# A change to a kernel

A Trainium2 kernel in raw Bass. Each change is traced through the code before it is run; then its result is given, and at the end why.

## The inputs

From the reference program:

~~~python
D_MODEL = 1024
BATCH = 1
SEQ = 512
DEPTH = 2
N_MIXERS = 2
Q_BLOCK = 128
NORM_EPS = 1e-6
FOX_HEADS = 16
FOX_HEAD_DIM = D_MODEL // FOX_HEADS
FOX_WIDTH = FOX_HEADS * FOX_HEAD_DIM
MLA_HEADS = 16
MLA_NOPE_DIM = 64
MLA_ROPE_DIM = 32
MLA_V_DIM = 64
MLA_Q_RANK = 384
MLA_KV_RANK = 256
ROPE_BASE = 10000.0
D_FF = 2816
CONV_WIDTH = 3
N_FOX_LAYERS = (DEPTH + 1) // 2
N_MLA_LAYERS = DEPTH // 2
kernel_name = 'hybrid_fox_mla_convffn_adaln'
_drawn_inputs = setup_inputs
def setup_inputs(seed: int = 0) -> dict:
    key = jax.random.key(seed)
    ks = jax.random.split(key, 20)
    D = D_MODEL
    nrm = jax.random.normal
    f32 = jnp.float32
    x = nrm(ks[0], (BATCH, SEQ, D), f32)
    c = nrm(ks[1], (BATCH, D), f32)
    ada_w = nrm(ks[2], (DEPTH, 2, D, 3 * D), f32) * D ** -0.5
    ada_b = 0.02 * nrm(ks[3], (DEPTH, 2, 3 * D), f32)
    fox_w_in = nrm(ks[4], (N_FOX_LAYERS, D, 3 * FOX_WIDTH + FOX_HEADS), f32) * D ** -0.5
    fox_w_in = fox_w_in.at[..., 3 * FOX_WIDTH:].multiply(0.1)
    fox_b_f = jnp.linspace(2.0, 6.0, FOX_HEADS, dtype=f32)[None, :] + 0.1 * nrm(ks[5], (N_FOX_LAYERS, FOX_HEADS), f32)
    fox_w_o = nrm(ks[6], (N_FOX_LAYERS, FOX_WIDTH, D), f32) * FOX_WIDTH ** -0.5
    mla_w_a = nrm(ks[7], (N_MLA_LAYERS, D, MLA_Q_RANK + MLA_KV_RANK + MLA_ROPE_DIM), f32) * D ** -0.5
    mla_g_q = 1.0 + 0.02 * nrm(ks[8], (N_MLA_LAYERS, MLA_Q_RANK), f32)
    mla_g_kv = 1.0 + 0.02 * nrm(ks[9], (N_MLA_LAYERS, MLA_KV_RANK), f32)
    mla_w_uq = nrm(ks[10], (N_MLA_LAYERS, MLA_Q_RANK, MLA_HEADS * (MLA_NOPE_DIM + MLA_ROPE_DIM)), f32) * MLA_Q_RANK ** -0.5
    mla_w_ukv = nrm(ks[11], (N_MLA_LAYERS, MLA_KV_RANK, MLA_HEADS * (MLA_NOPE_DIM + MLA_V_DIM)), f32) * MLA_KV_RANK ** -0.5
    mla_w_o = nrm(ks[12], (N_MLA_LAYERS, MLA_HEADS * MLA_V_DIM, D), f32) * (MLA_HEADS * MLA_V_DIM) ** -0.5
    ffn_w_in = nrm(ks[13], (DEPTH, D, 2 * D_FF), f32) * D ** -0.5
    ffn_conv_w = nrm(ks[14], (DEPTH, CONV_WIDTH, 2 * D_FF), f32) * CONV_WIDTH ** -0.5
    ffn_conv_b = 0.02 * nrm(ks[15], (DEPTH, 2 * D_FF), f32)
    ffn_w_out = nrm(ks[16], (DEPTH, D_FF, D), f32) * D_FF ** -0.5
    final_g = 1.0 + 0.02 * nrm(ks[17], (D,), f32)
    return {'x': x, 'c': c, 'ada_w': ada_w, 'ada_b': ada_b,
            'fox_w_in': fox_w_in, 'fox_b_f': fox_b_f, 'fox_w_o': fox_w_o,
            'mla_w_a': mla_w_a, 'mla_g_q': mla_g_q, 'mla_g_kv': mla_g_kv,
            'mla_w_uq': mla_w_uq, 'mla_w_ukv': mla_w_ukv, 'mla_w_o': mla_w_o,
            'ffn_w_in': ffn_w_in, 'ffn_conv_w': ffn_conv_w, 'ffn_conv_b': ffn_conv_b,
            'ffn_w_out': ffn_w_out, 'final_g': final_g}
def setup_inputs(seed=0):
    import zlib
    import numpy as np
    out = dict(_drawn_inputs(seed))
    spreads = {}
    factors = {'mla_g_q': 8.0, 'mla_g_kv': 8.0, 'ffn_conv_b': 3.645, 'final_g': 2.886}
    for name, (base, spread) in spreads.items():
        noise = np.random.default_rng([zlib.crc32(name.encode()), seed]).standard_normal(out[name].shape)
        drawn = base * np.exp(spread * noise) if base else spread * noise
        out[name] = jnp.asarray(drawn.astype(out[name].dtype))
    for name, factor in factors.items():
        out[name] = (out[name] * factor).astype(out[name].dtype)
    return out
~~~

## The kernel

This version passes the check below. Parts that the changes do not touch are left out, as marked.

~~~python
from contextlib import ExitStack
import numpy as np
import concourse.bass as bass
from concourse import mybir
F32 = mybir.dt.float32
F32R = mybir.dt.float32r
BF16 = mybir.dt.bfloat16
ALU = mybir.AluOpType
ACT = mybir.ActivationFunctionType
AX = mybir.AxisListType
P = 128
D = 1024
DT = D // P
S = 512
QB = S // P
HEADS = 16
HD = 64
PAIRS = HEADS // 2
ROPE = 32
MQ = HD + ROPE
QR, KVR = 384, 256
QRT, KVRT = QR // P, KVR // P
FF = 2816
FFT = FF // P
DOWN_K = (8, 7, 7)
SUBS = 4
MODT = 3 * DT
EPS = 1e-6
# ... lines 29 to 36 stand in the diff
C_MA = C_DOWN0 + 3 * DT
C_KR = C_MA + QRT + KVRT
C_MLA = C_KR + 1
C_MLAO = C_MLA + 2 * HEADS
# ... lines 41 to 43 left out
C_UP, C_DOWN = (C_UP0, C_UP1), (C_DOWN0, C_DOWN1)
T_F = 0
T_FOX = 1
T_FOXO = T_FOX + 3 * PAIRS
# ... lines 48 to 55 left out
T_UP, T_DOWN = (T_UP0, T_UP1), (T_DOWN0, T_DOWN1)
U_FOX, U_MLA = 0, HEADS * QB
FOX_TR = 2 * QB + 1
MLA_TR = QB + 1
R_FOX = 0
R_MLA = R_FOX + FOX_TR * PAIRS
# ... lines 62 to 67 left out
SQ_END = [sum(SSQ_TILES[:n + 1]) for n in range(len(SSQ_TILES))]
AW = 2 * D
# ... lines 70 to 75 stand in the diff
UP_TILES = A_LOADS + DT // 2
NORM2_ADA = UP_ADA + UP_TILES
NORM5_ADA = NORM2_ADA + DT // 2
# ... lines 79 to 85 stand in the diff
V_GQ = V_GF + DT
V_GKV = V_GQ + QRT
V_ROWS = V_GKV + KVRT
def chunk_k(n):
    if C_MLA <= n < C_MLAO:
        return QRT if (n - C_MLA) % 2 == 0 else KVRT
    for base in C_DOWN:
        if base <= n < base + 3 * DT:
# ... lines 94 to 101 stand in the diff
def slot_count(n):
    return 16 * sum(slot_loads(c) for c in range(n % 2, n + 1, 2))
def build(nc, x, c, ada_w, ada_b, fox_w_in, fox_b_f, fox_w_o, mla_w_a, mla_g_q, mla_g_kv,
          mla_w_uq, mla_w_ukv, mla_w_o, ffn_w_in, ffn_conv_w, ffn_conv_b, ffn_w_out, final_g,
          rope, out):
    with ExitStack() as ctx:
        def sb(name, shape, dt):
            return ctx.enter_context(nc.sbuf_tensor(name, shape, dt))
# ... lines 110 to 116 stand in the diff
                soft = room
        hh = sb("hh", [P, DT, S], F32R)
        hl = sb("hl", [P, DT, S], F32R)
        gh = sb("gh", [P, FFT * S], F32R)
# ... lines 121 to 127 left out
        rows = sb("rows", [P, S + GW], F32)
# ... lines 129 to 131 left out
        ident = sb("ident", [P, P], F32)
# ... lines 133 to 136 left out
        cols = sb("cols", [P, V_ROWS], F32)
        conv = sb("conv", [P, 2, 4, 2 * FFT], F32)
        mod = sb("mod", [P, SUBS, MODT], F32)
        csil = sb("csil", [P, DT], F32)
# ... lines 141 to 146 stand in the diff
        rsum = sb("rsum", [P, 8], F32)
        rinv = sb("rinv", [P, 8], F32)
        def bank(name):
            return ctx.enter_context(nc.psum_tensor(name, [P, S], F32))
        PJ = [bank(f"pj{i}") for i in range(2)]
        SC = [bank(f"sc{i}") for i in range(2)]
        TR = [bank(f"tr{i}") for i in range(2)]
        OV = [bank(f"ov{i}") for i in range(2)]
# ... lines 155 to 164 left out
        def pt32(h, b):
            o, step = (b * P, S) if h == 0 else ((QB - b) * S, S + P)
            return soft[:, o:o + step * (b + 1)].rearrange("p (k s) -> p k s", s=step)[:, :, 0:P]
# ... lines 168 to 173 stand in the diff
            return soft[:, (6 + 2 * par) * S:(7 + 2 * par) * S]
        def tr_half(bk):
            return TR[bk][:, 0:QB * HD].rearrange("p (k d) -> p k d", d=HD)
# ... lines 177 to 193 left out
        hpre = [tmp[:, 2 + i, :] for i in range(2)]
# ... lines 195 to 210 left out
        mm = sem("mm")
# ... lines 212 to 214 left out
        conv_in = sem("conv_in")
        rest_in = sem("rest_in")
        consts = sem("consts")
# ... lines 218 to 220 left out
        x_in = [sem(f"x_in{i}") for i in range(QB)]
        x_t = sem("x_t")
# ... lines 223 to 233 stand in the diff
        gate_ok = sem("gate_ok")
        ada_cols = sem("ada_cols")
        mod_pre = sem("mod_pre")
        mod_ok = sem("mod_ok")
# ... lines 238 to 245 left out
        pre = sem("pre")
        h_hi = sem("h_hi")
        h_lo = sem("h_lo")
# ... lines 249 to 275 left out
        out_s = sem("out_s")
# ... lines 277 to 286 stand in the diff
        block = ctx.enter_context(nc.Block())
# ... lines 288 to 290 left out
        def _(sp):
            vec = stage[:, 0, :]
            for src, r0, n in ((c.rearrange("b (t q) -> (b t) q", q=P), V_C, DT),
# ... lines 294 to 297 left out
                sp.dma_start(vec[r0:r0 + n, :], src).then_inc(vec_in, 16)
            for t in range(QB):
                sp.dma_start(xs[t], x[0, t * P:(t + 1) * P, :]).then_inc(x_in[t], 16)
            def slot_free(n):
                if not isinstance(n, int) or n >= 2:
                    sp.wait_ge(w_hi, n - 1)
                    sp.wait_ge(w_lo, n - 1)
# ... lines 305 to 336 stand in the diff
                    k0 = (g - DT) * GK * P
                    to = ada_w_sb[:, n % 2, :].rearrange("p (t n) -> p t n", n=D)
                    src = w[k0:k0 + GK * P, 2 * D:3 * D].rearrange("(t p) n -> p t n", p=P)
                sp.dma_start(to, src).then_inc(ada_in[n % 2], 16)
# ... lines 341 to 351 stand in the diff
                        slot_free(i * 2 + (base + j))
                        load(base + j, DT, src[:, bass.ds(i * (2 * P) + j * P, P)])
            def mlp(l):
# ... lines 355 to 373 left out
                with sp.Fori(0, DT // 2) as i:
                    for j in range(6):
                        k0 = sum(DOWN_K[:j % 3]) * P
                        kt = DOWN_K[j % 3]
                        slot_free(i * 6 + (C_DOWN[l] + j))
                        load(C_DOWN[l] + j, kt,
                             ffn_w_out[l][k0:k0 + kt * P, bass.ds(i * (2 * P) + (j // 3) * P, P)])
# ... lines 381 to 389 stand in the diff
                c0 = QR + j * P if j < KVRT else (j - KVRT) * P
                slot_free(C_MA + j)
                load(C_MA + j, DT, mla_w_a[0][:, c0:c0 + P])
# ... lines 393 to 417 left out
        def _(pool):
# ... lines 419 to 440 left out
            for row0 in (HD, MQ):
                pool.tensor_copy(k32(1)[row0:row0 + ROPE, :], k32(0)[HD:MQ, :]).then_inc(kr_twin, 1)
        @block.scalar
        def _(act):
            def split(n0, i=0, per=0):
                kt = chunk_k(n0)
                n = i * per + n0
                act.wait_ge(raw_in[n0 % 2], landed(n0, i, per))
                if per or n0 >= 2:
                    act.wait_ge(mm, n - 1)
                act.activation(wh[:, n0 % 2, 0:kt, :], raw[:, n0 % 2, 0:kt, :], ACT.Copy).then_inc(w_hi, 1)
            def norm(n):
                act.activation(early[:, n:n + 1], eps[:, 0:1], ACT.Sqrt)
# ... lines 454 to 464 stand in the diff
            act.activation(csil[:, :], cols[:, V_C:V_C + DT], ACT.Silu).then_inc(sil, 1)
            for t in range(QB):
                for f in range(2):
                    act.wait_ge(x_t, 2 * t + f + 1)
                    act.activation(xT[:, 4 * f:4 * f + 4, t * P:(t + 1) * P], SC[f][:, :], ACT.Copy
                                   ).then_inc(x_e, 1)
            act.wait_ge(x_e, 2 * QB)
            for kt in range(DT):
# ... lines 473 to 489 stand in the diff
            act.activation(fga[4], fga[3], ACT.Ln, bias=ones[0:HEADS, 0:1]).then_inc(fg_a, 1)
            def fox_q(n, par):
                act.wait_ge(mm, n + 1)
                act.activation(q_tile(gh, par), PJ[pbank(0, par)][:, :], ACT.Copy, scale=FOX_SCALE
                               ).then_inc(ev_a, 1)
            def fox_k(n, par):
                act.wait_ge(mm, n + 1)
                act.activation(k_tile(gh, par), PJ[pbank(1, par)][:, :], ACT.Copy).then_inc(ev_a, 1)
            def fox_v(n, par):
# ... lines 499 to 518 stand in the diff
                act.activation(prob[u % 4][:, 0:nc_], SC[u % 2][:, 0:nc_], ACT.Exp,
                               bias=nmax[:, u % 8:u % 8 + 1], accum_out=rsum[:, u % 8:u % 8 + 1]
# ... lines 521 to 525 left out
            def pair_take(t, done=0):
                act.wait_ge(pv, t * 2 + (2 * done + 2))
                act.activation(tile(gh, t), OV[0][:, :], ACT.Copy).then_inc(o_hi, 1)
            def fox_step(i, w, fill, nxt):
# ... lines 530 to 534 left out
                        exp(s, i * 16 + (U_FOX + s), d)
# ... lines 536 to 543 stand in the diff
                    split_after(n0 - 1, i, 6, nxt)
# ... lines 545 to 551 left out
            def split_after(n0, i, per, nxt):
                act.wait_ge(mm, i * per + (n0 + 1))
                if nxt is None:
                    split(n0 + 2, i, per)
                else:
# ... lines 557 to 568 stand in the diff
                    act.activation(ckv_tile(gh, j) if n == KVRT else hh[:, j, :],
                                   tmp[:, QRT + j if n == KVRT else j, :], ACT.Copy).then_inc(cn_hi, 1)
# ... lines 571 to 587 left out
            def mlp(l, norm_n):
                C, T = C_UP[l], T_UP[l]
# ... lines 590 to 614 left out
                C, T = C_DOWN[l], T_DOWN[l]
# ... lines 616 to 696 left out
            for f in range(2):
                for t in range(QB):
                    act.wait_ge(fin_t, QB * f + t + 1)
                    act.activation(xs[t][:, f * S:(f + 1) * S], SC[t % 2][:, :], ACT.Copy).then_inc(fin_e, 1)
        @block.vector
        def _(dve):
            def f32(ap):
                return ap.bitcast(F32)
            def split(n0, i=0, per=0):
                kt = chunk_k(n0)
                dve.wait_ge(w_hi, i * per + (n0 + 1))
                dve.tensor_tensor(wl[:, n0 % 2, 0:kt, :], raw[:, n0 % 2, 0:kt, :],
                                  f32(wh[:, n0 % 2, 0:kt, :]), ALU.subtract).then_inc(w_lo, 1)
            def split_after(n0, i, per, nxt):
                if nxt is None:
                    split(n0 + 2, i, per)
                elif nxt + n0 + 2 < C_END:
                    split(nxt + n0 + 2)
            def turned_cols(c0, n):
                return TR[0][:, c0:c0 + QB * n].rearrange("p (j q) -> p j q", q=QB)
# ... lines 717 to 727 stand in the diff
                dve.wait_ge(gate_cols, k + 1)
                dve.tensor_tensor(tiles(mod[:, k, 2 * DT:MODT], GT), turned_cols(2 * DT, GT),
                                  tiles(cols[:, V_B + MODT * k + 2 * DT:V_B + MODT * (k + 1)], GT), ALU.add
                                  ).then_inc(gate_ok, 1)
            def norm(n):
                dve.wait_ge(dev, n + 1)
                if n:
                    dve.wait_ge(diag_s, n)
                dve.reciprocal(stat[:, 1, :], stat[:, 0, :]).then_inc(rstd, 1)
                dve.wait_ge(rstd, n + 1)
                for b in range(QB):
# ... lines 739 to 746 stand in the diff
                    dve.scalar_tensor_tensor(out=hl[:, kt, :], in0=hpre[kt % 2], scalar=mod[:, k, kt:kt + 1],
# ... lines 748 to 753 stand in the diff
                                             scalar=mod[:, k, DT + kt:DT + kt + 1], in1=OV[1][:, :],
                                             op0=ALU.mult, op1=ALU.mult).then_inc(pre, 1)
                    if kt:
# ... lines 757 to 779 stand in the diff
            dve.wait_ge(fg_d, 3)
            dve.tensor_tensor_scan(fga[0], fga[5], fga[4], 0.0, ALU.mult, ALU.add).then_inc(fg_d, 1)
            dve.wait_ge(fg_d, 4)
            dve.wait_ge(pc, 11)
            dve.tensor_copy(cum[0:HEADS, :], fga[0]).then_inc(fg_d, 1)
            dve.wait_ge(fg_d, 5)
            dve.tensor_tensor(cum[32:32 + HEADS, :], fga[0], f32(cum[0:HEADS, :]), ALU.subtract).then_inc(fg_d, 1)
# ... lines 787 to 795 left out
            def fox_v(n_tile, par):
# ... lines 797 to 805 stand in the diff
                dve.tensor_reduce(nmax[:, u % 8:u % 8 + 1], SC[u % 2][:, 0:nc_], AX.X, ALU.max, negate=True
# ... lines 807 to 815 left out
            def pair_take(t, done=0):
                dve.wait_ge(o_hi, t + (done + 1))
                dve.tensor_tensor(tile(gl, t), OV[0][:, :], f32(tile(gh, t)), ALU.subtract).then_inc(o_lo, 1)
# ... lines 819 to 874 left out
            def mlp(l, k, norm_n):
                C, T = C_UP[l], T_UP[l]
# ... lines 877 to 909 left out
                C, T = C_DOWN[l], T_DOWN[l]
# ... lines 911 to 913 left out
                def down(i, nxt):
                    for j in range(6):
# ... lines 916 to 918 left out
                        if j % 3 == 2:
                            dve.wait_ge(mm, i * 6 + (C + j + 1))
# ... lines 921 to 923 left out
                dve.memset(ssq[:, :], 0.0).then_inc(ssq_s, 1)
# ... lines 925 to 930 stand in the diff
            norm(1)
            modulated(1, 1)
# ... lines 933 to 944 left out
            def latents_lo(n, done):
                first_ = QRT if n == KVRT else 0
                for j in range(n):
                    to, hi = (ckv_tile(gl, j), ckv_tile(gh, j)) if n == KVRT else (hl[:, j, :], hh[:, j, :])
                    dve.wait_ge(cn_hi, done + j + 1)
                    dve.tensor_tensor(to, tmp[:, first_ + j, :], f32(hi), ALU.subtract).then_inc(cn_lo, 1)
# ... lines 951 to 1030 left out
        def _(pe):
            def product(n0, i, per, j0, j1, rh, rl, bank_, start=True, stop=True):
                s = n0 % 2
                kts = chunk_k(n0)
                if j0 == 0:
                    pe.wait_ge(w_hi, i * per + (n0 + 1))
                    pe.wait_ge(w_lo, i * per + (n0 + 1))
                for j in range(j0, min(j1, 3 * kts)):
                    kt, term = divmod(j, 3)
                    ins = pe.matmul(bank_[:, :], (wl if term == 2 else wh)[:, s, kt, :],
                                    (rl if term == 1 else rh)(kt),
                                    start=start and j == 0, stop=stop and j == 3 * kts - 1)
                    if j == 3 * kts - 1:
                        ins.then_inc(mm, 1)
            def bank_free(tile_n):
                if not isinstance(tile_n, int) or tile_n >= 2:
                    pe.wait_ge(ev_a, tile_n - 1)
                    pe.wait_ge(ev_d, tile_n - 1)
# ... lines 1049 to 1052 left out
            def two_tiles(C, T, h0, lag=4):
                for kt in range(DT + lag):
                    if kt < DT:
                        if kt == 0:
                            bank_free(T)
                        pe.wait_ge(h_lo, h0 + kt + 1)
                        product(C, 0, 0, 3 * kt, 3 * kt + 3, h_h, h_l, PJ[T % 2])
                    if kt >= lag:
                        if kt == lag:
                            bank_free(T + 1)
                        product(C + 1, 0, 0, 3 * (kt - lag), 3 * (kt - lag) + 3, h_h, h_l, PJ[(T + 1) % 2])
            def norm(n, col):
                pe.wait_ge(ssq_s, SSQ_END[n])
                for b in range(QB):
                    ins = pe.matmul(OV[0][:, b:b + 1], ssq[:, b * P:(b + 1) * P], inv_n[:, col:col + 1],
                                    start=True, stop=True)
                ins.then_inc(mean, 1)
# ... lines 1070 to 1076 left out
            def spread(n):
                pe.wait_ge(diag_s, n + 1)
                pe.matmul(OV[1][:, :], ones[:, :], diag[:, :], start=True, stop=True).then_inc(rb, 1)
# ... lines 1080 to 1089 stand in the diff
                                        start=g == 0, stop=g == DT - 1)
                else:
# ... lines 1092 to 1098 stand in the diff
            def turn_row(row, n, c0):
                for j in range(n):
                    ins = pe.matmul(TR[0][:, c0 + QB * j:c0 + QB * (j + 1)], row[:, j * P:(j + 1) * P],
# ... lines 1102 to 1110 stand in the diff
                if k:
                    pe.wait_ge(gate_ok, k)
                turn_row(row_g, GT, 2 * DT).then_inc(gate_cols, 1)
            pe.wait_ge(consts, 6)
            pe.wait_ge(vec_in, 16 * 5)
            pe.transpose(TR[0][:, 0:V_ROWS], stage[0:V_ROWS, 0, :], ident[0:V_ROWS, 0:V_ROWS]).then_inc(cols_t, 1)
            for t in range(QB):
                pe.wait_ge(x_in[t], 16)
                for f in range(2):
                    if t:
                        pe.wait_ge(x_e, 2 * t + f - 1)
                    for q in range(4):
                        kt = 4 * f + q
# ... lines 1124 to 1143 stand in the diff
                    ins = pe.transpose(TR[1][:, j * 2 * FFT:(j + 1) * 2 * FFT],
# ... lines 1145 to 1167 stand in the diff
                nc_ = (b + 1) * P
                sc = SC[u % 2][:, 0:nc_]
# ... lines 1170 to 1191 left out
            def turn(u, unit, r, bk, h, b):
                pe.wait_ge(pn, unit + 1)
                for kb in range(b + 1):
                    ins = pe.transpose(TR[bk][:, kb * P:(kb + 1) * P] if h == 0 else
# ... lines 1196 to 1210 left out
            def pair_weighted(t, each, done_p=0, done_v=0):
                pe.wait_ge(p_out, t * 8 + (done_p + 8))
                pe.wait_ge(v_out, t * each + (done_v + each))
                for kb in range(QB):
                    for h in range(2):
                        o = pt_off(h, kb, kb)
                        ins = pe.matmul(OV[0][rows_of(h), kb * P:S],
                                        v32_half(h)[:, kb, :],
# ... lines 1219 to 1225 stand in the diff
                return tile(gl, kt)
            def out_fill(C, T, done, each, lo, hi):
                for n in range(lo, min(hi, EARLY[C])):
                    j, at = divmod(n, 3 * (DT - 1))
                    if at == 0:
                        bank_free(T + j)
                    if at % 3 == 0:
                        pe.wait_ge(o_lo, done + each * (at // 3 + 1))
# ... lines 1234 to 1243 left out
            def fox_step(i, w, fill, early):
# ... lines 1245 to 1250 left out
                    pair_scores(i * 16 + (U_FOX + 2 * w), i * 2 + j, j, d)
# ... lines 1252 to 1259 stand in the diff
                        fox_free(R + fox_turn(v))
# ... lines 1261 to 1269 stand in the diff
                if w < 8 and d == 1:
                    pe.wait_ge(ev_d, t0)
                    fox_free(R + (FOX_TR * j + 2))
                    for q in range(QB):
                        ins = pe.transpose(TR[FOX_TR * j % 2][:, q * P:(q + 1) * P],
                                           vT[:, q * P:(q + 1) * P], ident[:, :])
                    ins.then_inc(tr_r, 1)
# ... lines 1277 to 1281 left out
                fox_step(last, w, w < 4, 2 * (w - 4) if w >= 4 else None)
# ... lines 1283 to 1291 stand in the diff
                        bank_free(i * 2 + (T + j))
                        product(C + j, i, 2, 0, 3 * DT, g_h, g_l, PJ[(T + j) % 2])
            def mlp(l):
# ... lines 1295 to 1315 left out
                with pe.Fori(0, DT // 2) as i:
                    for j in range(6):
                        k0 = sum(DOWN_K[:j % 3])
                        if j % 3 == 0:
                            bank_free(i * 2 + (T_DOWN[l] + j // 3))
                        pe.wait_ge(g_lo, FFT * l + k0 + DOWN_K[j % 3])
# ... lines 1322 to 1327 stand in the diff
            mlp(0)
# ... lines 1329 to 1432 left out
~~~

## The check

Each version is built for the chip and then run in the instruction-level simulator with its race detector on. The run must end, and the outputs must be finite and agree with the reference within bounds. A version can fail by a data race, a semaphore race, a deadlock, NaN or inf, wrong values, a read of memory that it has not written, or a refusal by the build. The simulator fills memory that was never written with NaN and refuses most reads of bytes that still belong to an earlier tile. The race detector takes semaphore waits and drains, with what follows from them, as order. Queue order serves between TensorE's matmuls and transposes, except in the row-tile case below; on another engine it does not order a compute instruction's write after an earlier compute instruction's read, whatever the distance. It also counts as data races, when nothing orders them, two engines on one PSUM bank and 32-partition quadrant, reads included; two matmuls from different row tiles of one tiling mode into one bank and quadrant; and two Pool instructions in which different Q7 cores both read or both write the same 16 partitions, the cores being counted from each operand's start partition. A wait on an engine's compute instruction covers its earlier compute instructions. Most reads of SBUF or PSUM bytes last written under another tensor's name are refused, padding included.

## Change 1, to the kernel above

~~~diff
--- before.py
+++ after.py
@@ -29,8 +29,7 @@
 FOX_SCALE = float(HD) ** -0.5
 MLA_SCALE = float(MQ) ** -0.5
 MASKED = -1.0e30
-C_F = 0
-C_FOX = 1
+C_FOX = 0
 C_FOXO = C_FOX + 3 * PAIRS
 C_UP0 = C_FOXO + DT
 C_DOWN0 = C_UP0 + 2 * FFT
@@ -70,6 +69,10 @@
 GW = D // QB
 GT = GW // P
 GK = AW // D
+BLOCKS = 4
+BW = D // BLOCKS
+BT = BW // P
+GATE0 = DT // GK
 A_LOADS = DT + DT // GK
 NORM1_ADA = DT
 UP_ADA = A_LOADS
@@ -79,7 +82,11 @@
 AFTER_SCALE = {1: 2}
 AFTER_GATE = {0: 1, 2: 2}
 UP_FLAT = UP_TILES // 4
-LAST_FILL = (0, 4, 8, 10, 12, 14, 16, 18, 19, 20, 21)
+LAST_FILL = (0, 5, 9, 13, 17, 21, 26, 30, 34, 38, 42)
+FOX_ADA = {(0, 1): -4, (0, 2): -3, (0, 3): -2, (0, 4): -1,
+           (1, 1): 0, (1, 3): 1, (1, 5): 2, (1, 7): 3, (2, 1): 4, (2, 3): 5, (2, 5): 6, (2, 7): 7}
+FOX_ADA_LOAD = {(0, 0): -2, (0, 1): -1, (0, 2): 0, (0, 3): 1,
+                (1, 0): 2, (1, 2): 3, (1, 3): 4, (1, 5): 5, (2, 0): 6, (2, 2): 7, (2, 3): 8, (2, 5): 9}
 V_C = 0
 V_B = V_C + DT
 V_GF = V_B + SUBS * MODT
@@ -94,8 +101,6 @@
             return DOWN_K[(n - base) % 3]
     return DT
 def slot_loads(n):
-    if n == C_F:
-        return 2
     if n == C_KR or (C_MLA <= n < C_MLAO and (n - C_MLA) % 2 == 0):
         return 3
     return 1
@@ -110,7 +115,7 @@
         def sem(name):
             return ctx.enter_context(nc.semaphore(name))
         xT = sb("xT", [P, DT, S], F32)
-        with nc.sbuf_tensor("first_ada", [P, DT * 3 * D], F32) as room:
+        with nc.sbuf_tensor("first_ada", [P, DT * 2 * D], F32) as room:
             first_ada = room
         with nc.sbuf_tensor("below", [P, 2 * DT * S + FFT * S + DT * S], F32):
             with nc.sbuf_tensor("soft", [P, 10 * S], F32) as room:
@@ -141,6 +146,7 @@
         eps = sb("eps", [P, 1], F32)
         early = sb("early", [P, 8], F32)
         bf_sb = sb("bf_sb", [HEADS, 1], F32)
+        pick = sb("pick", [P, 2], F32)
         diag = sb("diag", [P, S], F32)
         stat = sb("stat", [P, 2, QB], F32)
         nmax = sb("nmax", [P, 8], F32)
@@ -168,6 +174,9 @@
         v32 = soft[:, 9 * S:10 * S]
         def v32_half(j):
             return v32.rearrange("p (k d) -> p k d", d=P)[:, :, j * HD:(j + 1) * HD]
+        f_raw = soft[:, 0:DT * HEADS].rearrange("p (t n) -> p t n", n=HEADS)
+        f_wh = gh[:, (FFT - 2) * S:(FFT - 2) * S + DT * HEADS].rearrange("p (t n) -> p t n", n=HEADS)
+        f_wl = gh[:, (FFT - 1) * S:(FFT - 1) * S + DT * HEADS].rearrange("p (t n) -> p t n", n=HEADS)
         def q32(par):
             return soft[:, (5 + 2 * par) * S:(6 + 2 * par) * S]
         def k32(par):
@@ -223,11 +232,17 @@
         x_e = sem("x_e")
         ada_in = [sem(f"ada_in{i}") for i in range(2)]
         ada_used = sem("ada_used")
-        ada0_in = [sem(f"ada0_in{i}") for i in range(DT)]
-        gate0_in = sem("gate0_in")
-        row_zero = sem("row_zero")
-        ada_row = sem("ada_row")
-        gate_row = sem("gate_row")
+        ada0_in = [sem(f"ada0_in{i}") for i in range(BLOCKS)]
+        f_in = sem("f_in")
+        f_hi = sem("f_hi")
+        f_lo = sem("f_lo")
+        f_mm = sem("f_mm")
+        pick_ok = sem("pick_ok")
+        block_row = sem("block_row")
+        block_sb = sem("block_sb")
+        block_cols = sem("block_cols")
+        block_pre = sem("block_pre")
+        block_ok = sem("block_ok")
         row_sb = sem("row_sb")
         gate_sb = sem("gate_sb")
         gate_cols = sem("gate_cols")
@@ -277,10 +292,13 @@
         xs = [tmp[:, 2 * i:2 * i + 2, :].rearrange("p a s -> p (a s)") for i in range(2)] + \
              [ada_w_sb[:, 0, i * D:(i + 1) * D] for i in range(2)]
         stage = tmp[:, 4:6, :].rearrange("p a (j q) -> p (a j) q", q=P)
-        first_w = first_ada[:, 0:DT * 2 * D].rearrange("p (t n) -> p t n", n=2 * D)
-        first_g = first_ada[:, DT * 2 * D:DT * 3 * D].rearrange("p (t n) -> p t n", n=D)
+        first_w = first_ada[:, :].rearrange("p (b t s n) -> p b t s n", b=BLOCKS, t=DT, s=2)
         row_w = rows[:, 0:S]
         row_g = rows[:, S:S + GW]
+        def block_psum(b):
+            return SC[b // 2][:, (b % 2) * BW:(b % 2 + 1) * BW]
+        def block_row_sb(b):
+            return rows[:, (b % 2) * BW:(b % 2 + 1) * BW]
         taps_in = ada_w_sb[:, 1, 0:8 * P].rearrange("p (j q) -> p j q", q=P)
         def gate_load(n):
             return n % A_LOADS >= DT
@@ -305,32 +323,33 @@
             def load(n0, kt, src, c0=0, c1=P):
                 sp.dma_start(raw[:, n0 % 2, 0:kt, c0:c1], src.rearrange("(t p) n -> p t n", p=P)
                              ).then_inc(raw_in[n0 % 2], 16)
-            for l in range(2):
-                for j in range(3):
-                    sp.dma_start(taps_in[0:2 * FFT, 4 * l + j, :],
-                                 ffn_conv_w[l, j].rearrange("(t q) -> t q", q=P)).then_inc(conv_in, 16)
-                sp.dma_start(taps_in[0:2 * FFT, 4 * l + 3, :],
-                             ffn_conv_b[l].rearrange("(t q) -> t q", q=P)).then_inc(conv_in, 16)
             fox = fox_w_in[0]
-            for kt in range(DT):
-                sp.dma_start(first_w[:, kt, :], ada_w[0, 0][kt * P:(kt + 1) * P, 0:2 * D]
-                             ).then_inc(ada0_in[kt], 16)
-                if kt == 3:
-                    load(C_F, DT, fox[:, 3 * D:3 * D + HEADS], 0, HEADS)
-                    load(C_F, DT, fox[:, 0:P - HEADS], HEADS, P)
-            load(C_FOX, DT, fox[:, 0:P])
-            sp.dma_start(first_g[:, :, :], ada_w[0, 0][:, 2 * D:3 * D].rearrange("(t p) n -> p t n", p=P)
-                         ).then_inc(gate0_in, 16)
+            for b in range(BLOCKS):
+                for h in range(2):
+                    k0 = h * (DT // 2)
+                    for side in range(2):
+                        c0 = side * D + b * BW
+                        sp.dma_start(first_w[:, b, k0:k0 + DT // 2, side, :],
+                                     ada_w[0, 0][k0 * P:(k0 + DT // 2) * P, c0:c0 + BW].rearrange(
+                                         "(t p) n -> p t n", p=P)).then_inc(ada0_in[b], 16)
+                if b == 1:
+                    sp.dma_start(f_raw[:, :, :], fox[:, 3 * D:3 * D + HEADS].rearrange("(t p) n -> p t n", p=P)
+                                 ).then_inc(f_in, 16)
+                    load(C_FOX, DT, fox[:, 0:P])
+                    for l in range(2):
+                        for j in range(3):
+                            sp.dma_start(taps_in[0:2 * FFT, 4 * l + j, :],
+                                         ffn_conv_w[l, j].rearrange("(t q) -> t q", q=P)).then_inc(conv_in, 16)
+                        sp.dma_start(taps_in[0:2 * FFT, 4 * l + 3, :],
+                                     ffn_conv_b[l].rearrange("(t q) -> t q", q=P)).then_inc(conv_in, 16)
+            load(C_FOX + 1, DT, fox[:, D:D + P])
             sp.dma_start(bf_sb[:, :], fox_b_f.rearrange("l h -> h l")).then_inc(rest_in, 16)
             sp.dma_start(rope_sb[HD:P, :], rope).then_inc(rest_in, 16)
-            for j in range(1, 6):
-                slot_free(C_FOX + j)
-                load(C_FOX + j, DT, fox[:, (j % 3) * D + (j // 3) * P:(j % 3) * D + (j // 3 + 1) * P])
             def ada_load(n):
                 k, g = divmod(n, A_LOADS)
                 w = ada_w[(k + 1) // 2, (k + 1) % 2]
-                if n >= 2:
-                    sp.wait_ge(ada_used, n - 1)
+                if n >= 2 - GATE0:
+                    sp.wait_ge(ada_used, n + (GATE0 - 1))
                 if g < DT:
                     to, src = ada_w_sb[:, n % 2, :], w[g * P:(g + 1) * P, 0:2 * D]
                 else:
@@ -341,11 +360,18 @@
             sp.wait_ge(x_t, 2 * QB)
             sp.wait_ge(cols_t, 2)
             for n in range(2):
-                ada_load(n)
-            with sp.Fori(0, (PAIRS - 2) // 2) as i:
+                ada_load(n - GATE0)
+            for j in range(2, 6):
+                slot_free(C_FOX + j)
+                load(C_FOX + j, DT, fox[:, (j % 3) * D + (j // 3) * P:(j % 3) * D + (j // 3 + 1) * P])
+            for i in range((PAIRS - 2) // 2):
                 for j in range(6):
-                    slot_free(i * 6 + (C_FOX + 6 + j))
-                    load(C_FOX + j, DT, fox[:, bass.ds(i * (2 * P) + ((2 + j // 3) * P + (j % 3) * D), P)])
+                    n = C_FOX + 6 * i + 6 + j
+                    c0 = (j % 3) * D + (2 * i + 2 + j // 3) * P
+                    slot_free(n)
+                    load(n, DT, fox[:, c0:c0 + P])
+                    if (i, j) in FOX_ADA_LOAD:
+                        ada_load(FOX_ADA_LOAD[i, j])
             def dense(base, src):
                 with sp.Fori(0, DT // 2) as i:
                     for j in range(2):
@@ -381,9 +407,6 @@
             for n in range(DT):
                 slot_free(C_FOXO + n)
                 load(C_FOXO + n, DT, fox_w_o[0][:, n * P:(n + 1) * P])
-                if n == 3:
-                    for g in range(2, DT + 2):
-                        ada_load(g)
             mlp(0)
             r0 = QR + KVR
             for j in range(QRT + KVRT):
@@ -454,11 +477,17 @@
                 act.wait_ge(mean, n + 1)
                 act.activation(stat[:, 0, :], OV[0][:, 0:QB], ACT.Sqrt, bias=eps[:, 0:1]).then_inc(dev, 1)
             def modulated(k):
-                act.wait_ge(mod_ok, k + 1)
+                act.wait_ge(mod_ok, k)
                 for kt in range(DT):
-                    act.wait_ge(pre, DT * k + kt + 1)
-                    act.activation(hh[:, kt, :], hpre[kt % 2], ACT.Identity,
-                                   bias=mod[:, k, kt:kt + 1]).then_inc(h_hi, 1)
+                    high(k, kt)
+            def high(k, kt):
+                act.wait_ge(pre, DT * k + kt + 1)
+                act.activation(hh[:, kt, :], hpre[kt % 2], ACT.Identity, bias=mod[:, k, kt:kt + 1]).then_inc(h_hi, 1)
+            def block_take(b):
+                act.wait_ge(block_row, b + 1)
+                if b >= 2:
+                    act.wait_ge(block_cols, b - 1)
+                act.activation(block_row_sb(b), block_psum(b), ACT.Copy).then_inc(block_sb, 1)
             act.wait_ge(cols_t, 1)
             act.activation(cols[:, :], TR[0][:, 0:V_ROWS], ACT.Copy).then_inc(cols_r, 1)
             act.wait_ge(cols_r, 1)
@@ -473,17 +502,33 @@
                 if kt >= 2:
                     act.wait_ge(ssq_s, kt)
                 act.activation(sqb[kt % 2], xT[:, kt, :], ACT.Square).then_inc(sq, 1)
+            norm(0)
+            for b in range(2):
+                block_take(b)
+            act.wait_ge(f_in, 16)
+            act.activation(f_wh[:, :, :], f_raw[:, :, :], ACT.Copy).then_inc(f_hi, 1)
+            split(C_FOX)
+            act.wait_ge(block_ok, 1)
+            high(0, 0)
+            high(0, 1)
+            act.wait_ge(block_ok, 2)
+            high(0, 2)
+            block_take(2)
+            high(0, 3)
+            act.wait_ge(block_ok, 3)
+            high(0, 4)
+            high(0, 5)
+            block_take(3)
+            act.wait_ge(block_ok, 4)
+            high(0, 6)
+            high(0, 7)
+            split(C_FOX + 1)
             act.wait_ge(cols_t, 2)
             act.activation(conv[:, :, :, :], TR[1][:, 0:16 * FFT], ACT.Copy).then_inc(cols_r, 1)
-            norm(0)
-            split(0)
-            act.wait_ge(ada_row, 1)
-            act.activation(row_w, PJ[0][:, :], ACT.Copy).then_inc(row_sb, 1)
-            split(1)
-            modulated(0)
-            split(2)
             act.wait_ge(ev_d, T_F + 1)
             act.activation(fga[2], fga[0], ACT.Abs).then_inc(ev_a, 1)
+            act.wait_ge(mm, C_FOX + 1)
+            split(C_FOX + 2)
             act.wait_ge(ev_a, T_F + 1)
             act.activation(fga[3], fga[2], ACT.Exp, scale=-1.0).then_inc(fg_a, 1)
             act.wait_ge(fg_a, 1)
@@ -499,20 +544,19 @@
                 act.wait_ge(mm, n + 1)
                 act.activation(vT[:, 0:S // 2], PJ[pbank(2, par)][:, 0:S // 2], ACT.Copy).then_inc(ev_a, 1)
             for j, take in enumerate((fox_q, fox_k)):
-                act.wait_ge(mm, C_FOX + j + 1)
-                split(C_FOX + j + 2)
+                if j:
+                    act.wait_ge(mm, C_FOX + j + 1)
+                    split(C_FOX + j + 2)
                 take(C_FOX + j, 0)
                 act.wait_ge(fg_d, 5 + j)
                 act.activation(cum[HD + 32 * j:HD + 32 * j + HEADS, :],
                                cum[32 * j:32 * j + HEADS, :].bitcast(F32), ACT.Copy).then_inc(cum_ok, 1)
-            act.wait_ge(gate_row, 1)
-            act.activation(row_g, OV[1][:, 0:GW], ACT.Copy).then_inc(gate_sb, 1)
             def mod_rows(k):
-                act.wait_ge(ada_used, A_LOADS * (k - 1) + DT)
-                act.activation(row_w, (PJ[(T_FOXO + 1) % 2] if k == 1 else SC[0])[:, :], ACT.Copy).then_inc(row_sb, 1)
+                act.wait_ge(ada_used, A_LOADS * (k - 1) + (DT + GATE0))
+                act.activation(row_w, (OV[1] if k == 1 else SC[0])[:, :], ACT.Copy).then_inc(row_sb, 1)
             def gate_rows(k):
-                act.wait_ge(ada_used, A_LOADS * k)
-                act.activation(row_g, SC[1][:, 0:GW], ACT.Copy).then_inc(gate_sb, 1)
+                act.wait_ge(ada_used, A_LOADS * k + GATE0)
+                act.activation(row_g, (SC[1] if k else OV[1])[:, 0:GW], ACT.Copy).then_inc(gate_sb, 1)
             def exp(u, unit, b):
                 nc_ = (b + 1) * P
                 act.wait_ge(nmax_s, unit + 1)
@@ -536,8 +580,6 @@
                 if w or not first(i):
                     for v in halves(w - 1):
                         turned(v % 2, v % 8 // 2, R + fox_turn(v), fox_turn(v) % 2)
-                if w == 8:
-                    mod_rows(1)
                 if (d == 1 and (j or not first(i))) or w == 8:
                     pair_take(i * 2 + (j - 1))
                 if w < 8 and d == 0:
@@ -557,12 +599,16 @@
                     split(nxt + n0 + 2)
             for w in range(8):
                 fox_step(0, w, True, None)
+                if w == 5:
+                    gate_rows(0)
             last = PAIRS // 2 - 1
             with act.Fori(1, last) as i:
                 for w in range(8):
                     fox_step(i, w, True, None)
             for w in range(9):
                 fox_step(last, w, w < 4, 6 * last)
+                if w == 1:
+                    mod_rows(1)
             def latents_hi(n, done):
                 for j in range(n):
                     act.wait_ge(cn_pre, done + j + 1)
@@ -717,11 +763,11 @@
             def tiles(ap, n):
                 return ap.rearrange("p (q j) -> p j q", j=n)
             def shift_scale(k):
-                dve.wait_ge(ada_cols, k + 1)
+                dve.wait_ge(ada_cols, k)
                 dve.tensor_tensor(tiles(mod[:, k, 0:2 * DT], QB), turned_cols(0, QB),
                                   tiles(cols[:, V_B + MODT * k:V_B + MODT * k + 2 * DT], QB), ALU.add
                                   ).then_inc(mod_pre, 1)
-                dve.wait_ge(mod_pre, k + 1)
+                dve.wait_ge(mod_pre, k)
                 dve.tensor_scalar(mod[:, k, DT:2 * DT], mod[:, k, DT:2 * DT], 1.0, None, ALU.add
                                   ).then_inc(mod_ok, 1)
             def gate(k):
@@ -739,8 +785,18 @@
                     ins = dve.tensor_scalar(diag[:, b * P:(b + 1) * P], ident[:, :], stat[:, 1, b:b + 1],
                                             None, ALU.mult)
                 ins.then_inc(diag_s, 1)
+            def block_shift_scale(b):
+                both = mod[:, 0, 0:2 * DT].rearrange("p (s t) -> p s t", s=2)[:, :, b * BT:(b + 1) * BT]
+                dve.wait_ge(block_cols, b + 1)
+                dve.tensor_tensor(both, TR[0][:, b * 2 * BT:(b + 1) * 2 * BT].rearrange("p (s t) -> p s t", s=2),
+                                  cols[:, V_B:V_B + 2 * DT].rearrange("p (s t) -> p s t", s=2)[:, :, b * BT:(b + 1) * BT],
+                                  ALU.add).then_inc(block_pre, 1)
+                scale = mod[:, 0, DT + b * BT:DT + (b + 1) * BT]
+                dve.wait_ge(block_pre, b + 1)
+                dve.tensor_scalar(scale, scale, 1.0, None, ALU.add).then_inc(block_ok, 1)
             def modulated(k, norm_n):
-                dve.wait_ge(mod_ok, k + 1)
+                if k:
+                    dve.wait_ge(mod_ok, k)
                 dve.wait_ge(rb, norm_n + 1)
                 def low(kt):
                     dve.wait_ge(h_hi, DT * k + kt + 1)
@@ -748,6 +804,12 @@
                                              in1=f32(hh[:, kt, :]), op0=ALU.add, op1=ALU.subtract
                                              ).then_inc(h_lo, 1)
                 for kt in range(DT):
+                    if k == 0 and kt in (0, 2, 4, 6):
+                        if kt == 0:
+                            block_shift_scale(1)
+                        elif kt > 2:
+                            block_shift_scale(kt // 2)
+                        dve.wait_ge(block_ok, kt // 2 + 1)
                     if kt >= 2:
                         dve.wait_ge(h_lo, DT * k + kt - 1)
                     dve.scalar_tensor_tensor(out=hpre[kt % 2], in0=xT[:, kt, :],
@@ -757,23 +819,26 @@
                         low(kt - 1)
                 low(DT - 1)
             dve.memset(ssq[:, :], 0.0).then_inc(ssq_s, 1)
-            dve.memset(PJ[0][:, :], 0.0).then_inc(row_zero, 1)
             for kt in range(DT):
                 dve.wait_ge(sq, kt + 1)
                 dve.wait_ge(ssq_s, kt + 1)
                 dve.tensor_tensor(ssq[:, :], ssq[:, :], sqb[kt % 2], ALU.add).then_inc(ssq_s, 1)
             norm(0)
-            split(0)
-            shift_scale(0)
-            split(1)
+            dve.wait_ge(consts, 6)
+            dve.tensor_tensor(pick[:, :], ident[:, 0:P:HD], ident[:, HD // 2:P:HD], ALU.add).then_inc(pick_ok, 1)
+            block_shift_scale(0)
+            dve.wait_ge(f_hi, 1)
+            dve.tensor_tensor(f_wl[:, :, :], f_raw[:, :, :], f32(f_wh[:, :, :]), ALU.subtract).then_inc(f_lo, 1)
+            split(C_FOX)
             modulated(0, 0)
-            split(2)
+            split(C_FOX + 1)
             dve.memset(fga[5], 1.0).then_inc(fg_d, 1)
-            dve.wait_ge(mm, C_F + 1)
+            dve.wait_ge(f_mm, 1)
             dve.wait_ge(rest_in, 32)
             dve.tensor_scalar(fga[0], PJ[T_F % 2][0:HEADS, :], bf_sb[:, 0:1], None, ALU.add).then_inc(ev_d, 1)
             dve.wait_ge(ev_d, T_F + 1)
             dve.tensor_scalar(fga[1], fga[0], 0.0, None, ALU.min).then_inc(fg_d, 1)
+            split(C_FOX + 2)
             dve.wait_ge(fg_d, 2)
             dve.wait_ge(fg_a, 2)
             dve.tensor_tensor(fga[4], fga[4], fga[1], ALU.subtract).then_inc(fg_d, 1)
@@ -797,9 +862,9 @@
                 dve.wait_ge(ev_a, n_tile + 1)
                 dve.tensor_copy(vT[:, S // 2:S], PJ[pbank(2, par)][:, S // 2:S]).then_inc(ev_d, 1)
             for j, take in enumerate((fox_q, fox_k)):
-                split(C_FOX + j + 2)
+                if j:
+                    split(C_FOX + j + 2)
                 take(T_FOX + j, 0)
-            gate(0)
             def maximum(u, unit, b):
                 nc_ = (b + 1) * P
                 dve.wait_ge(score, unit + 1)
@@ -925,6 +990,7 @@
                 with dve.Fori(0, DT // 2 - 1) as i:
                     down(i, None)
                 down(DT // 2 - 1, 6 * (DT // 2 - 1))
+            gate(0)
             dve.wait_ge(gate_ok, 1)
             dense(C_FOXO, T_FOXO, 0, 1)
             shift_scale(1)
@@ -1080,10 +1146,11 @@
             def ada_part(n):
                 k, g = divmod(n, A_LOADS)
                 w = ada_w_sb[:, n % 2, :]
-                to = PJ[(T_FOXO + 1) % 2] if k == 0 else SC[0]
+                to = SC[0] if k else OV[1]
+                gate_to = OV[1] if k < 0 else SC[1]
                 if n == 0:
-                    bank_free(T_FOXO + 1)
-                pe.wait_ge(ada_in[n % 2], 16 * (n // 2 + 1))
+                    pe.wait_ge(gate_sb, 1)
+                pe.wait_ge(ada_in[n % 2], 16 * ((n + GATE0) // 2 + 1))
                 if g < DT:
                     for i in range(QB):
                         ins = pe.matmul(to[32 * i:32 * i + 1, :], csil[:, g:g + 1], w[:, i * S:(i + 1) * S],
@@ -1092,7 +1159,7 @@
                     for t in range(GK):
                         kt = (g - DT) * GK + t
                         for i in range(QB):
-                            ins = pe.matmul(SC[1][32 * i:32 * i + 1, 0:GW], csil[:, kt:kt + 1],
+                            ins = pe.matmul(gate_to[32 * i:32 * i + 1, 0:GW], csil[:, kt:kt + 1],
                                             w[:, t * D + i * GW:t * D + (i + 1) * GW],
                                             start=kt == 0, stop=kt == DT - 1)
                 ins.then_inc(ada_used, 1)
@@ -1102,9 +1169,9 @@
                                     ident[:, 0:P:32], start=True, stop=True)
                 return ins
             def turn_scale(k):
-                pe.wait_ge(row_sb, k + 1)
-                if k:
-                    pe.wait_ge(mod_pre, k)
+                pe.wait_ge(row_sb, k)
+                if k > 1:
+                    pe.wait_ge(mod_pre, k - 1)
                 turn_row(row_w, QB, 0).then_inc(ada_cols, 1)
             def turn_gate(k):
                 pe.wait_ge(gate_sb, k + 1)
@@ -1124,20 +1191,31 @@
                         ins = pe.transpose(SC[f][:, q * P:(q + 1) * P], xs[t][:, kt * P:(kt + 1) * P],
                                            ident[:, :])
                     ins.then_inc(x_t, 1)
-            def modulation_rows(kt):
-                pe.wait_ge(ada0_in[kt], 16)
-                for i in range(4):
-                    ins = pe.matmul(PJ[0][32 * i:32 * i + 1, :], csil[:, kt:kt + 1], first_w[:, kt, i * S:(i + 1) * S],
-                                    start=kt == 0, stop=kt == DT - 1)
+            def block_rows(b):
+                pe.wait_ge(ada0_in[b], 16 * 4)
+                for kt in range(0, DT, 2):
+                    for side in range(2):
+                        for odd in range(2):
+                            at = 32 * (2 * side + odd)
+                            ins = pe.matmul(block_psum(b)[at:at + 1, :], csil[:, kt + odd:kt + odd + 1],
+                                            first_w[:, b, kt + odd, side, :], start=kt == 0, stop=kt == DT - 2)
+                ins.then_inc(block_row, 1)
+            def turn_block(b):
+                pe.wait_ge(block_sb, b + 1)
+                for j in range(BT):
+                    o = b * 2 * BT + j
+                    ins = pe.matmul(TR[0][:, o:o + BT + 1:BT], block_row_sb(b)[:, j * P:(j + 1) * P], pick[:, :],
+                                    start=True, stop=True)
+                ins.then_inc(block_cols, 1)
+            def f_product(kt):
+                for term in range(3):
+                    ins = pe.matmul(PJ[T_F % 2][0:HEADS, :], (f_wl if term == 2 else f_wh)[:, kt, :],
+                                    (h_l if term == 1 else h_h)(kt), start=kt == 0 and term == 0,
+                                    stop=kt == DT - 1 and term == 2)
                 if kt == DT - 1:
-                    ins.then_inc(ada_row, 1)
-            def gate_rows():
-                pe.wait_ge(gate0_in, 16)
-                for kt in range(DT):
-                    for i in range(QB):
-                        ins = pe.matmul(OV[1][32 * i:32 * i + 1, 0:GW], csil[:, kt:kt + 1],
-                                        first_g[:, kt, i * GW:(i + 1) * GW], start=kt == 0, stop=kt == DT - 1)
-                ins.then_inc(gate_row, 1)
+                    ins.then_inc(f_mm, 1)
+            def q_product(kt):
+                product(C_FOX, 0, 0, 3 * kt, 3 * kt + 3, h_h, h_l, PJ[T_FOX % 2])
             def taps():
                 pe.wait_ge(conv_in, 16 * 8)
                 for j in range(8):
@@ -1145,23 +1223,38 @@
                                        taps_in[0:2 * FFT, j, :], ident[0:2 * FFT, 0:2 * FFT])
                 ins.then_inc(cols_t, 1)
             pe.wait_ge(sil, 1)
-            pe.wait_ge(row_zero, 1)
-            for kt in range(2):
-                modulation_rows(kt)
+            pe.wait_ge(x_e, 2 * QB)
+            block_rows(0)
+            norm(0, 0)
+            block_rows(1)
+            spread(0)
+            pe.wait_ge(pick_ok, 1)
+            turn_block(0)
+            turn_block(1)
             taps()
-            norm(0, 0)
-            modulation_rows(2)
-            modulation_rows(3)
-            spread(0)
-            for kt in range(4, DT):
-                modulation_rows(kt)
-            turn_scale(0)
-            two_tiles(C_F, T_F, 0)
+            block_rows(2)
+            pe.wait_ge(f_hi, 1)
+            pe.wait_ge(f_lo, 1)
+            for kt in range(DT // 2):
+                pe.wait_ge(h_lo, kt + 1)
+                f_product(kt)
+                if kt == 1:
+                    turn_block(2)
+            for kt in range(DT // 2):
+                q_product(kt)
+            block_rows(3)
+            for kt in range(DT // 2, DT):
+                pe.wait_ge(h_lo, kt + 1)
+                f_product(kt)
+                if kt == DT // 2 + 1:
+                    turn_block(3)
+                    q_product(kt - 1)
+                    q_product(kt)
+            for kt in range(DT - 2, DT):
+                q_product(kt)
             for j in range(1, 3):
                 bank_free(T_FOX + j)
                 product(C_FOX + j, 0, 0, 0, 3 * DT, h_h, h_l, PJ[(T_FOX + j) % 2])
-            gate_rows()
-            turn_gate(0)
             pe.wait_ge(cum_ok, 2)
             pe.wait_ge(pc, 11)
             def scores(u, unit, par, b):
@@ -1219,7 +1312,7 @@
                                         soft[:, o:o + S - kb * P], start=kb == 0, stop=kb == QB - 1)
                         if kb == QB - 1:
                             ins.then_inc(pv, 1)
-            EARLY = {C_FOXO: 3 * (DT - 1), C_MLAO: 3 * (DT - 1) + 12}
+            EARLY = {C_FOXO: 6 * (DT - 1), C_MLAO: 3 * (DT - 1) + 12}
             def g_h(kt):
                 return tile(gh, kt)
             def g_l(kt):
@@ -1252,8 +1345,6 @@
                 if fill:
                     fox_fill(i, j, 18 * d, 18 * d + 9)
                 if early is not None:
-                    if early >= 2:
-                        ada_part(early - 2)
                     out_fill(C_FOXO, T_FOXO, 0, 1, LAST_FILL[early], LAST_FILL[early + 1])
                 if w or not first(i):
                     for v in halves(w - 1):
@@ -1261,9 +1352,9 @@
                         turn(v, i * 16 + (U_FOX + v), R + fox_turn(v), fox_turn(v) % 2, v % 2, v % 8 // 2)
                 if fill:
                     fox_fill(i, j, 18 * d + 9, 18 * d + 18)
+                if (i, w) in FOX_ADA:
+                    ada_part(FOX_ADA[i, w])
                 if early is not None:
-                    if early >= 2:
-                        ada_part(early - 1)
                     out_fill(C_FOXO, T_FOXO, 0, 1, LAST_FILL[early + 1], LAST_FILL[early + 2])
                 if d == 0 and (w or not first(i)):
                     pair_weighted(i * 2 + j - 1, 1)
@@ -1283,9 +1374,6 @@
             def dense(C, T, heads_done):
                 pe.wait_ge(o_lo, heads_done)
                 for j, a in enumerate((3 * (DT - 1), EARLY[C] - 3 * (DT - 1))):
-                    if a == 0:
-                        bank_free(T + j)
-                        pe.wait_ge(row_sb, 2)
                     product(C + j, 0, 0, a, 3 * DT, g_h, g_l, PJ[(T + j) % 2])
                 with pe.Fori(1, DT // 2) as i:
                     for j in range(2):
@@ -1322,6 +1410,7 @@
                         product(C_DOWN[l] + j, i, 6, 0, 3 * DOWN_K[j % 3], lambda kt: tile(gh, k0 + kt),
                                 lambda kt: tile(gl, k0 + kt), PJ[(T_DOWN[l] + j // 3) % 2],
                                 start=j % 3 == 0, stop=j % 3 == 2)
+            turn_gate(0)
             dense(C_FOXO, T_FOXO, PAIRS)
             turn_scale(1)
             norm_over(1, 0, NORM1_ADA)
~~~

### Trace

1. Hunks in the diff's order.
- Constants: `C_F` goes, `C_FOX = 0`; `BLOCKS = 4`, `BW = 256`, `BT = 2`, `GATE0 = 4`; new `LAST_FILL`, `FOX_ADA`, `FOX_ADA_LOAD`.
- `slot_loads`: the two-load case goes. `first_ada` shrinks from 3 to 2 `D` per `DT`.
- `pick` [P, 2]; `f_raw` in `soft`, `f_wh`/`f_wl` in `gh` tiles 20 and 21.
- Semaphores: four `ada0_in`, `f_*`, `pick_ok`, `block_*`; `row_zero`, `ada_row`, `gate_row`, `gate0_in` go.
- `block_psum(b)` is half of `SC[b // 2]`; `block_row_sb(b)` is half of the first 512 columns of `rows`.
- SP: block loads, `f_raw`, taps moved, unrolled fox loads with ada loads.
- ScalarE: `high`, `block_take`, reordered start, moved `mod_rows`/`gate_rows`.
- VectorE: `pick`, `block_shift_scale`, changed `modulated`, moved `gate(0)`.
- TensorE: `ada_part` targets, `block_rows`, `turn_block`, `f_product`, `q_product`, new prologue, `EARLY`, `dense`, `turn_gate(0)`.

2. Memory under new names. `first_ada` is 8*2*1024*4 = 65536 bytes per partition. `below` is 46*512*4 = 94208 bytes, so `soft` starts past `first_ada` and `f_raw` does not overlap it. `hh` is bytes 0..16383, `hl` 16384..32767, and `gh` starts at 32768; tile 20 of `gh` starts at 32768 + 20*2048 = 73728, past 65536. Each block of `first_w` is 8*2*256*4 = 16384 bytes: block 0 lies under `hh`, block 1 under `hl`, blocks 2 and 3 under `gh` tiles 0 to 15. `high(0, 0)` writes `hh` after `act.wait_ge(block_ok, 1)`, which follows `block_rows(0)`. `low(0)` writes `hl` after `block_shift_scale(1)`, which waits `block_cols` 2 and so follows `block_rows(1)`. These overlays are ordered.

3. Are unwritten PSUM rows read? `block_take` reads all 128 partitions, while the matmuls write rows 0, 32, 64 and 96. The removed memset of `PJ[0]` used to cover the rest. Here the bank is `SC`, already filled on 128 partitions by the x transposes, and `pe.wait_ge(x_e, 2 * QB)` follows their evacuation. The values are finite and `pick` multiplies them by zero. `pick` column 0 is one at partitions 0 and 32, column 1 at 64 and 96, matching `at = 32 * (2 * side + odd)`. The sums are right.

4. Accumulation bits. Each of the four rows is in its own quadrant, and `start=kt == 0` fires once per quadrant and block. By the Trainium skill's PSUM page, a start clears bits over the whole bank in the quadrants written, without touching data. Block 0's group has ended before block 1 starts, so the partial sums survive.

5. Semaphore counts for the loads: `ada0_in[b]` takes 2 halves * 2 sides = 4 increments of 16 and the wait is `16 * 4`, the total. `f_in` takes one. No partial count is awaited, so these close.

6. Bank sharing of blocks 0 and 1. `block_psum(0)` and `block_psum(1)` are both `SC[0]`, columns 0:256 and 256:512. TensorE order is `block_rows(0)`, `norm(0, 0)`, `block_rows(1)`, `spread(0)`. ScalarE order is `norm(0)`, `block_take(0)`, `block_take(1)`. Can `block_take(0)` read `SC[0]` while `block_rows(1)` writes it? The read waits only `block_row` 1. The write waits only `pe.wait_ge(ada0_in[1], 16 * 4)`, a DMA count with no link to ScalarE. Between them, `norm(0, 0)` waits `pe.wait_ge(ssq_s, SSQ_END[n])`, which covers the squares on ScalarE but nothing after `mean`; `block_take(0)` comes after ScalarE's own `act.wait_ge(mean, n + 1)`. The first TensorE wait that covers `block_take(0)` is `pe.wait_ge(block_sb, b + 1)` in `turn_block(0)`, after `block_rows(1)`.

7. The two touch disjoint columns, so does that save them? The PSUM page of the Trainium skill says a different address in the same bank and quadrant still collides. `block_take(0)` reads all four quadrants and `block_rows(1)` writes one row in each. The check counts two engines on one bank and quadrant as a race, reads included. Nothing orders this pair.

8. Blocks 2 and 3 in `SC[1]`: before `block_rows(3)` TensorE waits `h_lo` 4, that is `low(3)`, which waits `h_hi` 4 from `high(0, 3)`. ScalarE issues `block_take(2)` before `high(0, 3)`, so the wait covers the read. This pair is ordered, unlike the first.

9. `TR[0]` has a second case. `turn_block(0)` writes columns 0:4 and raises `block_cols` to 1; VectorE's `block_shift_scale(0)` then reads those columns. `turn_block(1)` follows at once, waits only `block_sb` 2, and writes columns 4:8 of the same bank over all 128 partitions. No VectorE semaphore stands between, so this pair is unordered too.

10. Progress of the loop. VectorE's iteration `kt` ends with `low(kt - 1)`, so `h_lo` is `kt` after it. In iteration 2, `low(1)` gives `h_lo` 2; TensorE runs `f_product(1)` and `turn_block(2)`, giving `block_cols` 3 for `block_shift_scale(2)` in iteration 4. That works. After iteration 5 `h_lo` is 5. Iteration 6 starts with `block_shift_scale(3)`, which waits `block_cols` 4.

11. Who raises `block_cols` to 4? Only `turn_block(3)`, under `if kt == DT // 2 + 1`, that is `kt` = 5. At `kt` = 5 TensorE has first passed `pe.wait_ge(h_lo, kt + 1)`, that is 6. `h_lo` 6 is `low(5)`, issued at the end of VectorE's iteration 6, behind the wait for `block_cols` 4. This is a cycle: TensorE waits for `low(5)`, VectorE for `turn_block(3)`. ScalarE's `block_take(3)` can finish without breaking it. The kernel would stop here even without the bank conflicts.

12. Later places, briefly. `ada_load(-4)` gives `divmod(-4, 12)` = (-1, 8), so `k` = -1, `w = ada_w[0, 0]` and the gate columns, as intended; the `ada_in` wait is 16*((-4 + 4)//2 + 1) = 16, which agrees. `gate_rows(0)` waits `ada_used` 4, and `FOX_ADA` puts parts -4 to -1 at steps 1 to 4 before ScalarE's step 5. These parts come after the cycle and cannot decide the result.

13. Ranking. Three faults stand: the unordered read of `SC[0]` against `block_rows(1)`, the like pair on `TR[0]`, and the cycle at `h_lo` 6 against `block_cols` 4. The `SC[0]` conflict lies in the first modulation block and the `TR[0]` one right after, both well before VectorE's iteration 6. No semaphore orders either pair on any schedule, so the race detector should meet them first. The remaining doubt is whether the stop is reported ahead of the race. The forecast is a data race on a PSUM bank.

Verdict before the run: it fails with a data race (chance of passing: 2 in 100).

### Result

The version failed with a data race.

~~~text
PsumBankConflict: PSUM bank conflict (core 0): PE WRITE(sc0) and the earlier Activation READ(sc0) both use PSUM bank 2, partitions 0-31, and nothing orders them: the earlier instruction is Activation instruction #21 and engine PE is only synchronized with Activation instructions through #18.
Prior Instruction I-700 : ACT Activation wait:S[block_row]>=1 out=[dt.float32@rows_set:[[768, 128], [1, 256]]] in=[dt.float32@sc0_set:[[512, 128], [1, 256]], 0, 1, 0] func=ActivationFunctionType.Copy  update:S[block_sb]++1
Current Instruction I-4305 :  PE Matmult wait:S[ada0_in1]>=64 out=[dt.float32@sc0_set+256:[[512, 1], [1, 256]]] in=[dt.float32@first_ada_set+4096:[[16384, 128], [1, 256]], dt.float32@csil_set:[[8, 128], [1, 1]]] start_tensor_calc=True stop_tensor_calc=False tile_size=(128, 32) tile_position=(0, 0) 
~~~

## Trying a fix

Step 6 found this fault: Activation I-700, waiting `block_row` 1, reads `sc0` while PE I-4305, waiting only `ada0_in1` 64, writes `sc0+256`; PE is synchronized through #18, short of #21. Steps 9 and 11 hold too: `TR[0]` needs a wait, `turn_block(3)` an earlier place.

~~~diff
--- before.py
+++ after.py
@@ -297,5 +297,5 @@
         row_g = rows[:, S:S + GW]
         def block_psum(b):
-            return SC[b // 2][:, (b % 2) * BW:(b % 2 + 1) * BW]
+            return SC[b % 2][:, (b // 2) * BW:(b // 2 + 1) * BW]
         def block_row_sb(b):
             return rows[:, (b % 2) * BW:(b % 2 + 1) * BW]
@@ -1203,4 +1203,6 @@
             def turn_block(b):
                 pe.wait_ge(block_sb, b + 1)
+                if b:
+                    pe.wait_ge(block_pre, b)
                 for j in range(BT):
                     o = b * 2 * BT + j
@@ -1247,6 +1249,7 @@
                 pe.wait_ge(h_lo, kt + 1)
                 f_product(kt)
+                if kt == DT // 2:
+                    turn_block(3)
                 if kt == DT // 2 + 1:
-                    turn_block(3)
                     q_product(kt - 1)
                     q_product(kt)
~~~

Blocks 0 and 1 now use different banks; `turn_block(0)` and `turn_block(1)` cover their reads before blocks 2 and 3 reuse them. `block_pre` orders each `TR[0]` read before the next write. At `kt` 4, `turn_block(3)` needs `h_lo` 5, `block_sb` 4 and `block_pre` 3, all reachable before VectorE's iteration 6. The added waits close no printed cycle. The main risk is a later fault in the rescheduled attention loop, partly in left-out lines. Chance of passing: 77 in 100.

The patched version passed the check.

The pass confirms that the three hunks together leave no reported conflict and no stop; none was tested alone, and the patched version was not run on a chip. It cures the fault and keeps the change. The `block_pre` wait rules out the overlap of `turn_block(1)` with the `TR[0]` read in `block_shift_scale(0)`, which is the conflict of step 9. For blocks 2 and 3 it repeats order that the `h_lo` waits at 2 and 5 already supply.

## Why change 1 failed

The rule is that of the Trainium skill's PSUM page: order is needed by bank and quadrant, and another address there still collides. Before the change all eight `modulation_rows` filled `PJ[0]` ahead of one read after `ada_row`, and one `turn_scale(0)` filled `TR[0]`, so within neither filling did a write follow a read.

A chip would likely be harmed too: if the accesses overlap in time, the PSUM page gives a `PSUM_COLLISION` error and mostly wrong read data.

The trace in hindsight. The forecast was right, and steps 6 and 7 decided it. Step 13's doubt about which fault is reported first is settled for the race.

Recounted, the faults of steps 9 and 11 are real in the code as well, though no run shows either alone: the one run before the patch ended at the first conflict, and the patched version mends all three.

In the patched version `turn_block(3)` stands at `kt` 4, behind `h_lo` 5, which VectorE reaches at the end of iteration 5, before it waits for `block_cols` 4.

To carry over. When work is cut into blocks sharing PSUM banks, check that any two accesses by different engines to one bank and quadrant are ordered, disjoint columns notwithstanding; when a loop's waits are interleaved, check that no awaited increment stands behind a wait that only code after the waiting one can satisfy.
